# A change to a kernel

A Trainium2 kernel in raw Bass. Each change is traced through the code before it is run; then its result is given, and at the end why.

## The inputs

From the reference program:

~~~python
D_MODEL = 2048
BATCH = 1
SEQ = 256
DEPTH = 2
CHUNK = 64
Q_BLOCK = 128
FOX_HEAD_DIM = 128
FOX_HEADS = D_MODEL // (2 * FOX_HEAD_DIM)
FOX_WIDTH = FOX_HEADS * FOX_HEAD_DIM
CONV_CHANNELS = D_MODEL - FOX_WIDTH
CONV_WIDTH = 31
IN0_WIDTH = 3 * FOX_WIDTH + FOX_HEADS + 2 * CONV_CHANNELS
GDN_HEAD_DIM = 128
GDN_QK_HEADS = D_MODEL // GDN_HEAD_DIM
GDN_V_HEADS = 2 * GDN_QK_HEADS
GDN_QK_WIDTH = GDN_QK_HEADS * GDN_HEAD_DIM
GDN_V_WIDTH = GDN_V_HEADS * GDN_HEAD_DIM
GDN_QKV_WIDTH = 2 * GDN_QK_WIDTH + GDN_V_WIDTH
SHORT_CONV = 4
IN1_WIDTH = GDN_QKV_WIDTH + GDN_V_WIDTH + 2 * GDN_V_HEADS
D_FF = -(-8 * D_MODEL // (3 * 256)) * 256
N_EVEN = (DEPTH + 1) // 2
N_ODD = DEPTH // 2
NORM_EPS = 1e-6
kernel_name = "hybrid_fox_conformer_gdn_trunk"
~~~

The reference program's inputs, by name, type and shape:

~~~text
x: float32 [1, 256, 2048]
norm_mix0: float32 [1, 2048]
w_in0: float32 [1, 2048, 5128]
fgate_bias0: float32 [1, 8]
conv_w0: float32 [1, 31, 1024]
conv_b0: float32 [1, 1024]
conv_ln_g0: float32 [1, 1024]
conv_ln_b0: float32 [1, 1024]
w_out0: float32 [1, 2048, 2048]
norm_mix1: float32 [1, 2048]
w_in1: float32 [1, 2048, 12352]
short_conv1: float32 [1, 4, 8192]
a_log1: float32 [1, 32]
dt_bias1: float32 [1, 32]
o_norm1: float32 [1, 128]
w_out1: float32 [1, 4096, 2048]
norm_ffn: float32 [2, 2048]
w_gate: float32 [2, 2048, 5632]
w_up: float32 [2, 2048, 5632]
w_down: float32 [2, 5632, 2048]
final_norm: float32 [2048]
~~~

## The kernel

This version passes the check below. Parts that the changes do not touch are left out, as marked.

~~~python
import math
from contextlib import ExitStack
import concourse.bass as bass
from concourse import mybir
F32 = mybir.dt.float32
F32R = mybir.dt.float32r
BF16 = mybir.dt.bfloat16
ALU = mybir.AluOpType
ACT = mybir.ActivationFunctionType
AX = mybir.AxisListType
P = 128
T = 256
TT = T // P
D = 2048
KT = D // P
GW = 512
GM = GW // P
# ... lines 18 to 24 left out
GLU_COL = F_COL + HEADS0
# ... lines 26 to 29 left out
SV = V_HEADS // SETS
BA_COL = 12288
DFF = 5632
G_MIX0, G_MIX1, G_FFN0, G_FFN1, G_FINAL = 0, 16, 32, 48, 64
CB, LG, LB, ON, NVEC = 80, 88, 96, 104, 105
NORM_COL = (G_MIX0, G_FFN0, G_MIX1, G_FFN1, G_FINAL)
class Group:
    def __init__(self, w, col, rhs, kind, kc=4, row=0, step=0, at=0, norm=None, k0=0):
        self.w, self.col, self.rhs, self.kind = w, col, rhs, kind
        self.kc, self.row, self.step, self.at, self.norm, self.k0 = kc, row, step, at, norm, k0
# ... lines 40 to 68 left out
def plan():
# ... lines 70 to 88 left out
    segs = [Segment("glu", 2, [Group("in0", GLU_COL, "x", "glu_val", step=GW, norm=0),
# ... lines 90 to 99 left out
    at = resid = pair = scaled = conv = silu = summed = 0
# ... lines 101 to 109 left out
        s.resid, s.pair = resid, pair
# ... lines 111 to 114 left out
def trunk(nc, x, norm_mix0, w_in0, fgate_bias0, conv_w0, conv_b0, conv_ln_g0, conv_ln_b0, w_out0,
# ... lines 116 to 122 left out
    segs = plan()
# ... lines 124 to 126 left out
    n_groups = sum(s.n * len(s.groups) for s in segs)
    ctx = ExitStack()
    with ctx:
# ... lines 130 to 134 left out
        def sb(name, shape, dt=F32, at=None):
            size = 2 if dt == BF16 else 4
            for s in shape[1:]:
                size *= s
            if at is None:
                at = region((size + 31) // 32 * 32)
            return nc.alloc_sbuf_tensor_at(name, shape, dt, offset=base + at)
# ... lines 142 to 150 left out
        xT = sb("xT", [P, KT, T], at=r_at)
# ... lines 152 to 155 left out
        gt = sb("gt", [P, GM, T], at=ut_at + 4096)
        tmp = sb("tmp", [P, 2, T])
        sq_acc = sb("sq_acc", [P, T])
        sq_one = sb("sq_one", [P, T])
        rms = sb("rms", [P, T])
        rstd = sb("rstd", [P, T])
        ident = sb("ident", [P, P])
        ones = sb("ones", [P, P])
        triu = sb("triu", [P, P])
        mask_fox = sb("mask_fox", [P, P])
        vec = sb("vec", [P, NVEC])
# ... lines 167 to 169 left out
        bias = sb("bias", [P, 72])
        eps = sb("eps", [P, 4])
        small = sb("small", [P, 2, 64])
        rms_c = sb("rms_c", [P, TT])
        rstd_c = sb("rstd_c", [P, TT])
        h1 = h_at + 32768
        qT = sb("qT", [P, HEADS0, T], at=h1)
        kT = sb("kT", [P, HEADS0, T], at=h1 + 8192)
        v_tok = sb("v_tok", [P, HEADS0, TT, P], at=h1 + 16384)
        ncT = sb("ncT", [HEADS0, T], at=h1 + 24576)
        logf = sb("logf", [P, TT, HEADS0], at=h1 + 25600)
        cq = sb("cq", [P, TT, HEADS0], at=h1 + 25664)
        mx = sb("mx", [P, 2, TT], at=h1 + 25728)
        rsum = sb("rsum", [P, 2, TT], at=h1 + 25760)
        rinv = sb("rinv", [P, 2, TT], at=h1 + 25792)
        sp = [sb(f"sp{n}", [P, 64], at=h1 + 28672 + 256 * n) for n in range(8)]
        u_pad = sb("u_pad", [P, CT, CONV_W - 1 + T], at=h_at + 16384)
        u_sq = sb("u_sq", [P, CT, T], at=x_at)
        prod = sb("prod", [P, 2, CT - CONV_DVE, T], at=ut_at)
        conv = sb("conv", [P, CT, T], at=xn_at)
# ... lines 190 to 195 stand in the diff
        wsm_s = sb("wsm_s", [P, KT, P], F32R, at=h1 + 20480)
        qk_in = sb("qk_in", [P, 2, SQ, T], at=h_at)
        ys = sb("ys", [P, SQ, T], at=h_at + 4096)
# ... lines 199 to 225 left out
        ctx.enter_context(nc.sbuf_tensor("arena", [P, top[0] // 4], F32))
        acc = ctx.enter_context(nc.psum_tensor("acc", [P, GM, GW], F32))
        aux = [ctx.enter_context(nc.psum_tensor(f"aux{n}", [P, 512], F32)) for n in range(4)]
        def sem(name):
            return ctx.enter_context(nc.semaphore(name))
        raw_in = [sem(f"raw_in{n}") for n in range(NCH)]
        hi_ready, lo_ready, w_used = sem("hi_ready"), sem("lo_ready"), sem("w_used")
        acc_ready, tmp_ready, acc_free = sem("acc_ready"), sem("tmp_ready"), sem("acc_free")
        const_in, x_in, const_step, const_pe, const_cp = (sem(n) for n in
            ("const_in", "x_in", "const_step", "const_pe", "const_cp"))
        x_trans, x_copied = sem("x_trans"), sem("x_copied")
        resid_added, sq_made, sq_added = sem("resid_added"), sem("sq_made"), sem("sq_added")
        ss_ready, rms_ready, rstd_ready = sem("ss_ready"), sem("rms_ready"), sem("rstd_ready")
        xn_ready, xsh_ready, xs_ready = sem("xn_ready"), sem("xsh_ready"), sem("xs_ready")
        gate_silu, h_prod, h_hi, h_ready = sem("gate_silu"), sem("h_prod"), sem("h_hi"), sem("h_ready")
        wsm_in, wsm_hi, wsm_lo, wsm_mm = [sem(f"wsm_in{n}") for n in range(2)], sem("wsm_hi"), sem("wsm_lo"), sem("wsm_mm")
        sp_dve, sp_act = sem("sp_dve"), sem("sp_act")
        fox_pe0, fox_cp = sem("fox_pe0"), sem("fox_cp")
        glu_sig, glu_made, conv_step = sem("glu_sig"), sem("glu_made"), sem("conv_step")
        conv_start, conv_act, conv_added = sem("conv_start"), sem("conv_act"), sem("conv_added")
        ln_pe, ln_dve, ln_act = sem("ln_pe"), sem("ln_dve"), sem("ln_act")
        fx_scores, fx_turned, fx_out = sem("fx_scores"), sem("fx_turned"), sem("fx_out")
        fx_biased, fx_masked, fx_max, fx_exp = sem("fx_biased"), sem("fx_masked"), sem("fx_max"), sem("fx_exp")
        fx_recip, fx_normed, fx_copied = sem("fx_recip"), sem("fx_normed"), sem("fx_copied")
        fx_hi, fx_lo, ln_hi, ln_lo = sem("fx_hi"), sem("fx_lo"), sem("ln_hi"), sem("ln_lo")
        gg_pe, gg_dve, gg_act = sem("gg_pe"), sem("gg_dve"), sem("gg_act")
        sc_step, conv_silu = sem("sc_step"), sem("conv_silu")
        l2_act, l2_pe, l2_dve = sem("l2_act"), sem("l2_pe"), sem("l2_dve")
        gd_pe = [sem(f"gd_pe{a}") for a in range(SQ)]
        gd_dve = [sem(f"gd_dve{a}") for a in range(SQ)]
        gd_act = [sem(f"gd_act{a}") for a in range(SQ)]
        gd_pool, inv_dve, rms_o = sem("gd_pool"), sem("inv_dve"), sem("rms_o")
        rows_out, rows_in = sem("rows_out"), sem("rows_in")
        ld_out, ld_in, xd_out, xd_in = sem("ld_out"), sem("ld_in"), sem("xd_out"), sem("xd_in")
        pool_mark, act_mark = sem("pool_mark"), sem("act_mark")
# ... lines 261 to 267 stand in the diff
            before = None
            for s in segs:
                last = len(s.groups) - 1
# ... lines 271 to 298 left out
        def resid_no(here):
            return here.s.resid + (here.g.at if here.s.name == "in1_last" else here.i)
# ... lines 301 to 309 left out
        def diag8(t):
            return t[:].rearrange("p (d r) -> p d r", d=4)[:, :, 0:256].rearrange("p d (j c) -> p d j c", c=32)
        def square(t, r, c, n):
# ... lines 313 to 325 stand in the diff
                for c in range(NCH):
                    if not is_first(G):
                        sp_e.wait_ge(lo_ready, 8 * G + 2 * c - 6)
                    r0 = g.row + c * g.kc * P
# ... lines 330 to 339 stand in the diff
            steps = [0]
            def link(ins):
                steps[0] += 1
                ins.then_inc(const_step, 1)
                pool.wait_ge(const_step, steps[0])
# ... lines 345 to 347 left out
            link(pool.memset(ident[:], 0.0))
            select(ident[:], [[-1, P]], 0, 1, fill=1.0, op=ALU.not_equal)
            link(pool.memset(ones[:], 1.0))
            link(pool.memset(triu[:], 1.0))
            select(triu[:], [[1, P]], 0, -1)
            link(pool.memset(mask_fox[:], 0.0))
            select(mask_fox[:], [[-1, P]], 0, 1, fill=NEG)
# ... lines 355 to 370 stand in the diff
            def post(here):
                s, i, g, G = here.s, here.i, here.g, here.G
                if g.kind == "resid":
                    R = resid_no(here)
                    for m in range(GM):
                        pool.wait_ge(acc_free, 4 * G + m + 1)
                        apart(pool)
                        row = resid_row(here, m)
                        nc.gpsimd.tensor_tensor(row, row, ut[:, m], ALU.add).then_inc(resid_added, 1)
                    if g.norm is not None:
                        for m in range(GM):
                            n = 16 * g.norm + 4 * i + m
                            pool.wait_ge(resid_added, 4 * R + m + 1)
                            pool.wait_ge(sq_added, n)
                            apart(pool)
                            row = resid_row(here, m)
                            nc.gpsimd.tensor_tensor(sq_one[:], row, row, ALU.mult).then_inc(sq_made, 1)
                            pool.wait_ge(sq_made, n + 1)
                            nc.gpsimd.tensor_tensor(sq_acc[:], sq_acc[:], sq_one[:], ALU.add).then_inc(sq_added, 1)
                if g.kind == "glu_gate":
                    pool.wait_ge(glu_sig, i + 1)
                    nc.gpsimd.tensor_tensor(u_pad[:, 4 * i:4 * i + 4, CONV_W - 1:], gt[:], ut[:],
                                            ALU.mult).then_inc(glu_made, 1)
                if g.kind == "up":
# ... lines 395 to 397 left out
                    nc.gpsimd.tensor_tensor(ut[:], gt[:], ut[:], ALU.mult).then_inc(h_prod, 1)
# ... lines 399 to 408 left out
            def visit(here, before, kc):
# ... lines 410 to 414 left out
                if here.starts and g.kind == "resid" and g.norm is not None:
                    pool.wait_ge(ss_ready, g.norm)
                    pool.memset(sq_acc[:], 0.0).then_inc(sq_zeroed, 1)
                    pool.wait_ge(sq_zeroed, g.norm)
# ... lines 419 to 447 left out
        def scalar_program(act):
            def split_hi(G, c, kc, h):
                if kc == 1 and h == 1:
                    return
                act.wait_ge(raw_in[c], 16 * G + 16)
                if not (isinstance(G, int) and G == 0 and c < 2):
                    if c == 1:
                        act.wait_ge(acc_ready, 4 * G)
                    else:
                        act.wait_ge(w_used, 3 * G + (c - 1 if c else 0))
                k = slice(0, min(2, kc)) if h == 0 else slice(2, kc)
                nc.scalar.activation(w_hi[:, c % 2, k], raw[:, c, k], ACT.Copy).then_inc(hi_ready, 2 if kc == 1 else 1)
            def sums(G, m):
                act.wait_ge(acc_ready, 4 * G + m + 1)
                if not (is_first(G) and m < 2):
                    act.wait_ge(acc_free, 4 * G + m - 1)
                nc.scalar.activation(tmp[:, m % 2], acc[:, m, T:2 * T], ACT.Copy).then_inc(tmp_ready, 1)
            def values(here, m):
                if m % 2:
# ... lines 467 to 469 left out
                    nc.scalar.activation(v_tok[:, 4 * here.i:4 * here.i + 4, t, :],
                                         acc[:, 2 * t, :].rearrange("p (h c) -> p h c", h=4), ACT.Copy,
                                         scale=rstd_c[:, t:t + 1]).then_inc(acc_free, 2)
            def post(here):
                s, i, g, G = here.s, here.i, here.g, here.G
                if g.kind == "gate":
                    act.wait_ge(scaled, here.scaled + 1)
                    nc.scalar.activation(gt[:], gt[:], ACT.Silu).then_inc(gate_silu, 1)
                if g.kind == "glu_gate":
                    act.wait_ge(scaled, here.scaled + 1)
                    nc.scalar.activation(gt[:], gt[:], ACT.Sigmoid).then_inc(glu_sig, 1)
                if g.kind == "resid" and g.norm in (1, 2, 3):
# ... lines 482 to 484 left out
                    nc.scalar.activation(xs[:, bass.ds(4 * i, 4), 0, :], xn[:, 0], ACT.Copy).then_inc(xsh_ready, 1)
            def og_upper(c0, count, src):
                for c in range(c0, c0 + count):
# ... lines 488 to 490 left out
                    nc.scalar.activation(dst[:, k:k + 4, 0, :], src[:, a:a + 4], ACT.Copy).then_inc(og_hi, 1)
            rows = [(norm_mix0, G_MIX0, 16), (norm_mix1, G_MIX1, 16), (norm_ffn, G_FFN0, 32),
                    (final_norm, G_FINAL, 16), (conv_b0, CB, 8), (conv_ln_g0, LG, 8), (conv_ln_b0, LB, 8),
                    (o_norm1, ON, 1)]
            for src, r, n in rows:
                flat = src if len(src.shape) == 1 else src.rearrange("a b -> (a b)")
                act.dma_start(vrow[r:r + n, 0, :], flat.rearrange("(a b) -> a b", b=P)).then_inc(const_in, 16)
            cw = conv_w0[0].rearrange("w (c p) -> (w c) p", p=P)
            act.dma_start(vrow[0:124, 1, :], cw[0:124]).then_inc(const_in, 16)
            act.dma_start(vrow[0:124, 2, :], cw[124:248]).then_inc(const_in, 16)
            sw = short_conv1[0].rearrange("w (c p) -> (w c) p", p=P)
            act.dma_start(vrow[:, 3, :], sw[0:128]).then_inc(const_in, 16)
            act.dma_start(vrow[:, 4, :], sw[128:256]).then_inc(const_in, 16)
            act.dma_start(brow[:, 0:8], fgate_bias0).then_inc(const_in, 16)
            act.dma_start(brow[:, 8:40], a_log1).then_inc(const_in, 16)
# ... lines 506 to 527 stand in the diff
                if s.name == "qkv" and i == 1 and b == 0:
                    steps[0] = fox_act(act)
                if s.name == "out0b" and here.starts:
# ... lines 531 to 544 left out
                for c in range(NCH):
                    def split(h):
                        if c < NCH - 1:
                            split_hi(G, c + 1, g.kc, h)
                        elif kc:
                            split_hi(G + 1, 0, kc, h)
# ... lines 551 to 554 left out
                    if c == 3 and before is not None and before.g.kind.startswith("gdn"):
                        silu_act(act, before)
                    if s.name == "in1_last" and b == 2 and c == 1:
                        act.wait_ge(og_back, 32)
# ... lines 559 to 565 stand in the diff
                        tick(steps)
                    if s.name == "qkv" and c < NCH - 1:
                        conv_taps_act(act, *ADDS(12 * i + 4 * b + c))
# ... lines 569 to 573 left out
                            conv_taps_act(act, *ADDS(12 * i + 4 * b + c))
                            tick(steps, WOVEN(s, i, c))
                if (s.deltanet and b == len(s.groups) - 1) or (s.name == "out0b" and here.starts):
# ... lines 577 to 588 stand in the diff
                    tick(steps)
                if m is not None:
                    sum_(m)
# ... lines 592 to 618 left out
        def norm_act(act, n):
            act.wait_ge(ss_ready, n + 1)
            nc.scalar.activation(rms[:], aux[0][:, 0:T], ACT.Sqrt, bias=eps[:, 0:1], scale=1.0 / D).then_inc(rms_ready, 1)
            nc.scalar.activation(rms_c[:], aux[0][:, T:T + TT], ACT.Sqrt, bias=eps[:, 0:1], scale=1.0 / D)\
                .then_inc(rms_ready, 1)
# ... lines 624 to 639 left out
        def small_act(act, which, n):
            act.wait_ge(wsm_in[which], 16)
            nc.scalar.activation(wsm_s[:, :, 0:n], wsm[:, :, 0:n], ACT.Copy).then_inc(wsm_hi, 1)
        def softplus_act(act, n):
            act.wait_ge(sp_dve, SPD * n + 3)
            nc.scalar.activation(sp[2][:], sp[1][:], ACT.Exp, scale=-1.0).then_inc(sp_act, 1)
            act.wait_ge(sp_dve, SPD * n + 4)
            nc.scalar.activation(sp[4][:], sp[3][:], ACT.Ln).then_inc(sp_act, 1)
        def fox_gate_act(act):
            act.wait_ge(fox_pe0, 1)
            nc.scalar.activation(ncT[:], aux[1][0:HEADS0, 0:T], ACT.Copy, scale=-math.sqrt(P)).then_inc(fox_cp, 1)
            nc.scalar.activation(cq[:].rearrange("p t h -> p (t h)"), aux[2][:, 0:16], ACT.Copy).then_inc(fox_cp, 1)
        def fox_act(act):
# ... lines 653 to 660 left out
            def turned(n):
                for p in range(2):
                    act.wait_ge(fx_turned, 2 * n + p + 1)
                    nc.scalar.activation(pT[:, p], aux[2 * p + 1][:, 0:384], ACT.Copy).then_inc(fx_copied, 1)
# ... lines 665 to 668 left out
            def ln_high(half):
                cs = slice(4 * half, 4 * half + 4)
                for c in range(4 * half, 4 * half + 4):
                    last = nc.scalar.activation(u_sq[:, c], conv[:, c], ACT.Silu, scale=vec[:, LG + c:LG + c + 1],
                                                bias=vec[:, LB + c:LB + c + 1])
# ... lines 674 to 701 left out
            for t in range(TT):
                last = nc.scalar.activation(rms[:, t * P:(t + 1) * P], aux[2 * t + 1][:, 384:512], ACT.Sqrt,
                                            bias=eps[:, 0:1], scale=1.0 / 1024)
# ... lines 705 to 730 left out
        def gdn_act(act, j):
# ... lines 732 to 735 left out
            for n in range(4):
# ... lines 737 to 739 left out
                nc.scalar.activation(qk_sq[:, n // 2, 2 * (n % 2):2 * (n % 2) + 2, :].rearrange("p a t -> p (a t)"),
                                     aux[n][:], ACT.Ln, bias=eps[:, 1:2] if q else eps[:, 0:1],
                                     scale=float(P) if q else 1.0).then_inc(l2_act, 1)
# ... lines 743 to 746 left out
            for h in range(SV):
# ... lines 748 to 750 left out
                row = bass.ds(SV * j + h, 1)
# ... lines 752 to 755 left out
            for h in range(SV):
# ... lines 757 to 759 left out
                row = bass.ds(SV * j + h, 1)
# ... lines 761 to 804 left out
        def vector_program(dve):
# ... lines 806 to 817 left out
            def room(here, before):
# ... lines 819 to 829 left out
                elif kind == "up":
                    if not (isinstance(i, int) and i + s.pair == 0):
                        dve.wait_ge(h_ready, s.pair + i)
                    dve.wait_ge(resid_added, 4 * s.resid)
                elif kind == "glu_val" and i:
                    dve.wait_ge(glu_made, i)
                elif kind.startswith("gdn"):
                    dve.wait_ge(resid_added, 4 * s.resid)
# ... lines 838 to 844 left out
            def gain_split(n, i):
                for k in range(4):
                    kt = 4 * i + k
# ... lines 848 to 854 left out
            def post(here):
# ... lines 856 to 858 left out
                if g.kind == "resid":
                    if g.norm in (1, 2, 3):
                        dve.wait_ge(resid_added, 4 * resid_no(here) + 4)
                        dve.wait_ge(xs_ready, 4 * g.norm + here.i)
                        gain_split(g.norm, here.i)
                    return
                dve.wait_ge(acc_free, 4 * here.G + 4)
# ... lines 866 to 875 left out
            def conv_step_of(here, q):
# ... lines 877 to 885 left out
                for m in range(2 * (q % 2), 2 * (q % 2) + 2):
# ... lines 887 to 889 left out
                    else:
                        last = nc.vector.scalar_tensor_tensor(gt[:, m, s:T], ut[:, m, 0:T - s], w, gt[:, m, s:T],
                                                              ALU.mult, ALU.add)
                last.then_inc(sc_step, 1)
            def long_conv(s, i, b, c):
                n = 4 * b + c
                if s.name == "glu" and i == 1:
                    conv_taps_dve(dve, *TAPS(n - 8))
                if s.name == "qkv":
                    n += 12 * i
                    conv_taps_dve(dve, *TAPS(n))
                    if n == 0:
                        conv_start_dve(dve)
                    if c < NCH - 1:
# ... lines 904 to 911 stand in the diff
                    kt = 4 * c + k
                    last = nc.vector.tensor_scalar(xn[:, c % 2, k], xT[:, kt], vec[:, G_MIX0 + kt:G_MIX0 + kt + 1], None,
                                                   ALU.mult)
# ... lines 915 to 921 left out
            def visit(here, before, kc):
# ... lines 923 to 936 left out
                for c in range(NCH):
# ... lines 938 to 946 left out
                    if c < NCH - 1 or not on:
                        split(1)
                    if s.name == "in1_last" and b == 2 and c == 1:
# ... lines 950 to 956 stand in the diff
                        tick(steps)
                    if c < NCH - 1:
                        long_conv(s, i, b, c)
# ... lines 960 to 983 left out
                if (s.deltanet and b == len(s.groups) - 1) or (s.name == "out0b" and here.starts):
                    for _ in steps[0]:
# ... lines 986 to 1011 stand in the diff
                                    xs[:, 4 * c:4 * c + 4, 0, :].bitcast(F32), ALU.subtract).then_inc(xs_ready, 1)
        def norm_dve(dve, n):
            dve.wait_ge(rms_ready, 2 * n + 2)
            nc.vector.reciprocal(rstd[:], rms[:]).then_inc(rstd_ready, 1)
            nc.vector.reciprocal(rstd_c[:], rms_c[:]).then_inc(rstd_ready, 1)
            dve.wait_ge(rstd_ready, 2 * n + 2)
        def narrow_dve(dve, here, c):
            n = here.G - here.s.first
            if here.s.name == "glu":
# ... lines 1021 to 1042 left out
        def fox_gate_dve(dve):
# ... lines 1044 to 1048 left out
            def link(ins):
                steps[0] += 1
                ins.then_inc(sp_dve, 1)
                dve.wait_ge(sp_dve, steps[0])
# ... lines 1053 to 1058 left out
            nc.vector.tensor_tensor(s0, ps[:, :, 0], s0, ALU.add).then_inc(fg_tmp, 1)
            dve.wait_ge(fg_tmp, 1)
            nc.vector.tensor_tensor(s0, s0, rstd_c[:].unsqueeze(2).to_broadcast([P, TT, HEADS0]), ALU.mult).then_inc(fg_tmp, 1)
            dve.wait_ge(fg_tmp, 2)
            nc.vector.tensor_tensor(s0, s0, fb, ALU.add).then_inc(fg_tmp, 1)
# ... lines 1064 to 1080 left out
        def gates_dve1(dve):
            z, az, e, u, ln, d, m, r = (t[:] for t in sp)
            ps = aux[3][:, 0:256].rearrange("p (t two n) -> p t two n", t=TT, two=2)
            nc.vector.tensor_tensor(small[:], ps[:, :, 0], small[:], ALU.add).then_inc(fg_tmp, 1)
# ... lines 1085 to 1089 left out
            def link(ins):
                steps[0] += 1
                ins.then_inc(sp_dve, 1)
                dve.wait_ge(sp_dve, steps[0])
# ... lines 1094 to 1127 left out
        def conv_taps_act(act, lo, hi):
            if lo == 0 and hi:
                act.wait_ge(glu_made, 2)
            for k in range(lo + 1, hi + 1):
                if k > 2:
                    act.wait_ge(conv_added, k - 2)
                for m in range(CT - CONV_DVE):
                    ct = CONV_DVE + m
                    last = nc.scalar.activation(prod[:, k % 2, m], u_pad[:, ct, k:k + T], ACT.Copy,
                                                scale=conv_w[:, k, ct:ct + 1])
# ... lines 1138 to 1232 left out
        def gdn_dve(dve, j):
# ... lines 1234 to 1239 left out
            for a in range(SQ):
# ... lines 1241 to 1243 left out
                for b in range(2):
                    h = 2 * a + b
                    row = bass.ds(SV * j + h, 1)
# ... lines 1247 to 1317 left out
        def invert(dve, j):
            done = [0]
            def link(ins):
                done[0] += 1
                ins.then_inc(inv_dve, 1)
# ... lines 1323 to 1343 left out
            def cols(m):
# ... lines 1345 to 1410 left out
        def gdn_pool(pool, j):
# ... lines 1412 to 1442 left out
            for half in range(2):
                pool.dma_start(Lb[64 * half:64 * half + 64, 0:1024], l_diag).then_inc(ld_in, 16)
# ... lines 1445 to 1462 left out
        def fox_pool(pool):
            for h in range(HEADS0):
                pool.wait_ge(fx_biased, h + 1)
                w = sc[:, h % 2].rearrange("p t (x c) -> p (t x) c", c=P)[:, 0:4:3, :]
                pool.affine_select(out=w, in_=w, compare_op=ALU.is_ge, fill=NEG, base=0,
# ... lines 1468 to 1475 stand in the diff
            tr(aux[2][:, 0:128], vrow[:, 3, :], ident[:]).then_inc(const_pe, 1)
# ... lines 1477 to 1490 stand in the diff
                for t in range(TT):
                    last = mm(aux[0][:, T + t:T + t + 1], sq_acc[:, t * P:(t + 1) * P], ones[:, 0:1], start=True, stop=True)
                last.then_inc(ss_ready, 1)
            def narrow(which, n):
                pe.wait_ge(wsm_lo, which + 1)
                for t in range(TT):
                    o = aux[3][:, 2 * n * t:2 * n * (t + 1)]
                    for k in range(KT):
                        fr = slice(t * P, (t + 1) * P)
                        mm(o, xs[:, k, 0, fr], wsm_s[:, k, 0:2 * n], start=k == 0, stop=k == KT - 1,
                           skip_group_check=True)
                        last = mm(o[:, 0:n], xs[:, k, 1, fr], wsm_s[:, k, 0:n], start=False, stop=k == KT - 1,
                                  skip_group_check=True)
                last.then_inc(wsm_mm, 1)
            pe.wait_ge(const_step, N_CONST)
            pe.wait_ge(const_cp, 4)
            steps = [iter(())]
            def values(here, c):
                G = here.G
                for low, tokens in V_QUARTER if c < NCH - 1 else V_LAST:
# ... lines 1511 to 1513 left out
                    for t, k, h in ((t, k, h) for t in tokens for k in range(4) for h in range(1 if low else 2)):
                        kk = 4 * c + k
                        if kk == 0 and h == 0 and not low:
                            pe.wait_ge(acc_free, 4 * G + 2 * t - 3)
# ... lines 1518 to 1524 left out
            def visit(here, before, kc_):
# ... lines 1526 to 1534 left out
                for c in range(NCH):
                    pe.wait_ge(hi_ready, 8 * G + 2 * c + 2)
                    if s.name in NORMED and here.starts:
                        pe.wait_ge(xs_ready, 4 * g.norm + c + 1)
# ... lines 1539 to 1553 left out
                    for low, rows in QUARTER if c < NCH - 1 else LAST_QUARTER:
                        if low:
                            pe.wait_ge(lo_ready, 8 * G + 2 * c + 2)
                        for n, (m, k) in enumerate((m, k) for m in rows for k in range(g.kc)):
                            if c == 0 and not low and k == 0:
                                if is_first(G):
                                    pe.wait_ge(x_copied, KT)
                                else:
                                    pe.wait_ge(acc_free, 4 * G + m - 3)
                            kk = g.kc * c + k
                            end = kk == NCH * g.kc - 1
                            cols = slice(m * P, (m + 1) * P)
                            if low:
                                last = mm(acc[:, m, T:2 * T], w_lo[:, c % 2, k, cols], r[:, kk, 0], start=False,
# ... lines 1568 to 1570 left out
                                elif c < NCH - 1 and (m, k) == (GM - 1, g.kc - 1):
                                    last.then_inc(w_used, 1)
                            else:
                                mm(acc[:, m, :], w_hi[:, c % 2, k, cols], r[:, kk], start=kk == 0, stop=end,
# ... lines 1575 to 1581 stand in the diff
                n = G - s.first
                if s.name == "glu" and n == 0:
                    narrow(0, HEADS0)
                if s.name == "glu" and n == 1:
                    pe.wait_ge(fox_lf, 1)
                    for t in range(TT):
                        o = aux[2][:, 8 * t:8 * t + 8]
                        for q in range(t + 1):
                            w = triu if q == t else ones
# ... lines 1591 to 1599 left out
                if s.name == "in1_first" and n == 1:
# ... lines 1601 to 1603 left out
                    mm(aux[2][:, 0:V_HEADS], ones[:], gate_g[:, 0], start=True, stop=True).then_inc(gg_pe, 1)
                    for t in range(TT):
                        mm(aux[3][0:V_HEADS, t * P:(t + 1) * P], gate_g[:, t], triu[:], start=True, stop=True)
                    mm(aux[3][0:V_HEADS, 2 * P:2 * P + 1], gate_g[:, 0], ones[:, 0:1], start=True, stop=True)\
                        .then_inc(gg_pe, 1)
                if s.deltanet and b == len(s.groups) - 1:
# ... lines 1610 to 1624 stand in the diff
        def fox_pe(pe, mm, tr):
            clock, qkv = [0], seg_of["qkv"][0]
            def scores(n):
                pe.wait_ge(scaled, qkv.scaled + (2 if n < 2 else 4))
                pe.wait_ge(fox_cp, 2)
                for p in range(2):
                    h = 2 * n + p
                    sel = ident[0:HEADS0, h:h + 1].to_broadcast([HEADS0, P])
# ... lines 1633 to 1647 left out
            def outputs(n):
                pe.wait_ge(acc_free, 4 * (qkv.first + (3 if n < 2 else 6)))
# ... lines 1650 to 1688 left out
        def gdn_pe(pe, mm, tr, j):
            clock = [0]
            def fr(t):
# ... lines 1692 to 1815 left out
NORMED = ("glu", "gu0", "in1_first")
# ... lines 1817 to 1834 left out
N_CONST_PE = 3
# ... lines 1836 to 1868 left out
~~~

## The check

Each version is built for the chip and then run in the instruction-level simulator with its race detector on. The run must end, and the outputs must be finite and agree with the reference within bounds. A version can fail by a data race, a semaphore race, a deadlock, NaN or inf, wrong values, a read of memory that it has not written, or a refusal by the build. The simulator fills memory that was never written with NaN and refuses most reads of bytes that still belong to an earlier tile.

## Change 1, to the kernel above

~~~diff
--- before.py
+++ after.py
@@ -190,6 +190,8 @@
         sc = sb("sc", [P, 2, 2, T])
         pT = sb("pT", [P, 2, 384], at=h1 + 28672)
         stage = sb("stage", [P, TT, D], at=h1)
+        sq_all = sb("sq_all", [P, KT * T], at=h1)
+        xg = sb("xg", [P, KT, T], at=h1 + 16384)
         vrow = sb("vrow", [P, 5, P], at=h_at)
         brow = sb("brow", [1, 72], at=h_at + 4096)
         wsm = sb("wsm", [P, KT, 64], at=h1 + 16384)
@@ -261,7 +263,10 @@
         fg_tmp, fox_lf = sem("fg_tmp"), sem("fox_lf")
         og_saved, og_back, scaled = sem("og_saved"), sem("og_back"), sem("scaled")
         og_hi, og_ready, sq_zeroed = sem("og_hi"), sem("og_ready"), sem("sq_zeroed")
-        y_made, y_pe, y_out, out_sent = sem("y_made"), sem("y_pe"), sem("y_out"), sem("out_sent")
+        y_pe, y_out, out_sent = sem("y_pe"), [sem(f"y_out{t}") for t in range(TT)], sem("out_sent")
+        x_half, sq_tiles, sq_tree = sem("x_half"), sem("sq_tiles"), sem("sq_tree")
+        xg_made, xg_last, y_sq, y_ss, y_rms, y_rstd = (sem(n) for n in
+            ("xg_made", "xg_last", "y_sq", "y_ss", "y_rms", "y_rstd"))
         def rhs_of(g):
             return {"x": xs, "h0": hs[0], "h1": hs[1]}[g.rhs][:, g.k0:]
         def walk(eng, visit, peel_first=True):
@@ -313,13 +318,19 @@
             return t[:, 0:1024].rearrange("p (j c) -> p j c", c=32)[:, r:r + n, c:c + n]
         def tiles(t, a):
             return t[:, 2 * a:2 * a + 2].rearrange("p b t c -> p (b t) c")
+        def y_bank(g, t):
+            return aux[2 * g + t][:] if g < 2 else acc[:, 2 * g - 4 + t, :]
+        def NORM_AT(s):
+            return 2 if s.name == "glu" else 1
         def tick(steps, n=1):
             for _ in range(n):
                 next(steps[0], None)
         def is_first(G):
             return isinstance(G, int) and G == 0
         def sync_program(sp_e):
-            sp_e.dma_start(stage[:], x.rearrange("o (t p) d -> p (o t) d", p=P)).then_inc(x_in, 16)
+            for half, landed in enumerate((x_half, x_in)):
+                cols = slice(half * D // 2, (half + 1) * D // 2)
+                sp_e.dma_start(stage[:, :, cols], x[0, :, cols].rearrange("(t p) d -> p t d", p=P)).then_inc(landed, 16)
             def load(here, before, kc):
                 g, G = here.g, here.G
                 w = weights[g.w]
@@ -330,10 +341,10 @@
                     col = bass.ds(g.col + g.step * here.i, GW)
                     sp_e.dma_start(raw[:, c, 0:g.kc], w[r0:r0 + g.kc * P, col].rearrange("(k p) n -> p k n", p=P))\
                         .then_inc(raw_in[c], 16)
-            sp_e.wait_ge(const_in, 16 * 15)
+            sp_e.wait_ge(x_half, 16)
             walk(sp_e, load, peel_first=False)
             for t in range(TT):
-                sp_e.wait_ge(y_out, 15 + t)
+                sp_e.wait_ge(y_out[t], 4)
                 sp_e.dma_start(out[0, t * P:(t + 1) * P, :], stage[:, t]).then_inc(out_sent, 16)
             sp_e.wait_ge(out_sent, 16 * TT)
         def pool_program(pool):
@@ -355,16 +366,7 @@
             for n, v in enumerate((EPS, P * EPS)):
                 link(pool.memset(eps[:, n:n + 1], v))
             assert steps[0] == N_CONST, steps[0]
-            pool.wait_ge(const_pe, 6)
             link(pool.memset(u_pad[:, :, 0:CONV_W - 1], 0.0))
-            link(pool.memset(sq_acc[:], 0.0))
-            for k in range(KT):
-                pool.wait_ge(x_copied, k + 1)
-                if k:
-                    pool.wait_ge(sq_added, k)
-                nc.gpsimd.tensor_tensor(sq_one[:], xT[:, k], xT[:, k], ALU.mult).then_inc(sq_made, 1)
-                pool.wait_ge(sq_made, k + 1)
-                nc.gpsimd.tensor_tensor(sq_acc[:], sq_acc[:], sq_one[:], ALU.add).then_inc(sq_added, 1)
             def resid_row(here, m):
                 t0 = 4 * (here.g.at if here.s.name == "in1_last" else here.i)
                 return xT[:, bass.ds(t0 + m, 1), :].rearrange("p a t -> p (a t)")
@@ -506,22 +508,27 @@
             act.dma_start(brow[:, 40:72], dt_bias1).then_inc(const_in, 16)
             act.dma_start(wsm[:, :, 0:HEADS0], w_in0[0, :, F_COL:F_COL + HEADS0]
                            .rearrange("(k p) n -> p k n", p=P)).then_inc(wsm_in[0], 16)
+            def x_copy(k):
+                act.wait_ge(x_trans, k // 2 + 1)
+                for h in range(2):
+                    nc.scalar.activation(xT[:, k + h], acc[:, (k // 2) % 4, h * T:(h + 1) * T], ACT.Copy)\
+                        .then_inc(x_copied, 1)
+            for k in range(0, 8, 2):
+                x_copy(k)
             act.wait_ge(const_pe, 6)
             nc.scalar.activation(vec[:], aux[0][:, 0:NVEC], ACT.Copy).then_inc(const_cp, 1)
             nc.scalar.activation(conv_w[:].rearrange("p w c -> p (w c)"), aux[1][:, 0:248], ACT.Copy).then_inc(const_cp, 1)
             nc.scalar.activation(short_w[:].rearrange("p w c -> p (w c)"), aux[2][:, 0:256], ACT.Copy).then_inc(const_cp, 1)
             nc.scalar.activation(bias[:], aux[3][:, 0:72], ACT.Copy).then_inc(const_cp, 1)
-            for k in range(0, KT, 2):
-                act.wait_ge(x_trans, k // 2 + 1)
-                for h in range(2):
-                    nc.scalar.activation(xT[:, k + h], acc[:, (k // 2) % 4, h * T:(h + 1) * T], ACT.Copy)\
-                        .then_inc(x_copied, 1)
+            for k in range(8, KT, 2):
+                x_copy(k)
             act.wait_ge(const_step, N_CONST)
             for c in range(4):
                 act.wait_ge(xn_ready, c + 1)
                 nc.scalar.activation(xs[:, 4 * c:4 * c + 4, 0, :], xn[:, c % 2], ACT.Copy).then_inc(xsh_ready, 1)
-            split_hi(0, 0, 4, 0)
-            split_hi(0, 0, 4, 1)
+                if c == 1:
+                    split_hi(0, 0, 4, 0)
+                    split_hi(0, 0, 4, 1)
             steps = [iter(())]
             def visit(here, before, kc):
                 s, i, b, g, G = here.s, here.i, here.b, here.g, here.G
@@ -559,7 +566,17 @@
                         og_upper(2, 2, qk_old)
                     if c == 0 and before is not None:
                         post(before)
-                    if here.starts and c == 1 and g.norm is not None and g.kind != "resid" and s.name in NORMED:
+                    if s.name == "glu" and here.starts and c == 0:
+                        for half in range(2):
+                            nc.scalar.activation(sq_all[:, half * 2048:(half + 1) * 2048],
+                                                 xT[:, 8 * half:8 * half + 8].rearrange("p k t -> p (k t)"), ACT.Square)\
+                                .then_inc(sq_tiles, 1)
+                    if s is segs[-1] and isinstance(i, int) and i == s.n - 1 and c:
+                        act.wait_ge(resid_added, 4 * (s.resid + c))
+                        for k in range(4 * c - 4, 4 * c):
+                            last = nc.scalar.activation(xg[:, k], xT[:, k], ACT.Copy, scale=vec[:, G_FINAL + k:G_FINAL + k + 1])
+                        last.then_inc(xg_made, 1)
+                    if here.starts and c == NORM_AT(s) and g.norm is not None and g.kind != "resid" and s.name in NORMED:
                         norm_act(act, g.norm)
                     narrow_act(act, here, c)
                     if WOVEN(s, i, c):
@@ -577,12 +594,13 @@
                     for _ in steps[0]:
                         pass
             walk(act, visit)
-            norm_act(act, 4)
-            for k in range(KT // 2):
-                act.wait_ge(y_pe, k + 1)
-                for t in range(TT):
-                    nc.scalar.activation(stage[:, t, k * T:(k + 1) * T], aux[(2 * k + t) % 4][:, 0:T], ACT.Copy)\
-                        .then_inc(y_out, 1)
+            act.wait_ge(y_ss, 1)
+            nc.scalar.activation(rms_c[:], acc[:, 3, 0:TT], ACT.Sqrt, bias=eps[:, 0:1], scale=1.0 / D).then_inc(y_rms, 1)
+            act.wait_ge(y_rstd, 1)
+            for g in range(4):
+                act.wait_ge(y_pe, 2 * g + 1)
+                nc.scalar.activation(stage[:, 0, g * GW:(g + 1) * GW], y_bank(g, 0), ACT.Copy, scale=rstd_c[:, 0:1])\
+                    .then_inc(y_out[0], 1)
         def in_turn(steps, on, sum_, split):
             for n, m in enumerate((0, None, 1, None, 2, 3)):
                 if on and n in (0, 1, 3, 4):
@@ -904,8 +922,8 @@
                         conv_adds_dve(dve, *ADDS(n))
             dve.wait_ge(const_step, N_CONST)
             dve.wait_ge(const_cp, 4)
-            dve.wait_ge(x_copied, KT)
             for c in range(4):
+                dve.wait_ge(x_copied, 4 * c + 4)
                 if c >= 2:
                     dve.wait_ge(xs_ready, c - 1)
                 for k in range(4):
@@ -950,7 +968,15 @@
                         og_lower(2, 2, qk_old)
                     if c == 0 and before is not None:
                         post(before)
-                    if here.starts and c == 1 and s.name in NORMED:
+                    if s.name == "glu" and here.starts and c == 0:
+                        dve.wait_ge(sq_tiles, 2)
+                        for n in (2048, 1024, 512):
+                            dve.wait_ge(sq_tree, (2048, 1024, 512).index(n))
+                            nc.vector.tensor_tensor(sq_all[:, 0:n], sq_all[:, 0:n], sq_all[:, n:2 * n], ALU.add)\
+                                .then_inc(sq_tree, 1)
+                        dve.wait_ge(sq_tree, 3)
+                        nc.vector.tensor_tensor(sq_acc[:], sq_all[:, 0:T], sq_all[:, T:2 * T], ALU.add).then_inc(sq_added, KT)
+                    if here.starts and c == NORM_AT(s) and s.name in NORMED:
                         norm_dve(dve, g.norm)
                     narrow_dve(dve, here, c)
                     if WOVEN(s, i, c):
@@ -986,26 +1012,24 @@
                         pass
             here = walk(dve, visit)
             R, i = resid_no(here), here.i
-            dve.wait_ge(sq_added, 16 * 4 + 4 * i)
             for m in range(GM):
                 row = xT[:, 4 * i + m]
                 dve.wait_ge(acc_free, 4 * here.G + m + 1)
                 nc.vector.tensor_tensor(row, row, ut[:, m], ALU.add).then_inc(resid_added, 1)
+            dve.wait_ge(resid_added, 4 * R + 4)
+            last_rows = xT[:, 4 * i:4 * i + 4]
+            nc.vector.tensor_tensor(gt[:], last_rows, last_rows, ALU.mult).then_inc(y_sq, 1)
             for m in range(GM):
-                row, n = xT[:, 4 * i + m], 16 * 4 + 4 * i + m
-                one = tmp[:, m % 2]
-                dve.wait_ge(resid_added, 4 * R + m + 1)
-                nc.vector.tensor_tensor(one, row, row, ALU.mult).then_inc(sq_made, 1)
-                dve.wait_ge(sq_made, n + 1)
-                dve.wait_ge(sq_added, n)
-                nc.vector.tensor_tensor(sq_acc[:], sq_acc[:], one, ALU.add).then_inc(sq_added, 1)
-            norm_dve(dve, 4)
-            for c in range(4):
-                for k in range(4):
-                    kt = 4 * c + k
-                    last = nc.vector.scalar_tensor_tensor(xT[:, kt], xT[:, kt], vec[:, G_FINAL + kt:G_FINAL + kt + 1],
-                                                          rstd[:], ALU.mult, ALU.mult)
-                last.then_inc(y_made, 1)
+                k = 4 * i + m
+                last = nc.vector.tensor_scalar(xg[:, k], xT[:, k], vec[:, G_FINAL + k:G_FINAL + k + 1], None, ALU.mult)
+            last.then_inc(xg_last, 1)
+            dve.wait_ge(y_rms, 1)
+            nc.vector.reciprocal(rstd_c[:], rms_c[:]).then_inc(y_rstd, 1)
+            dve.wait_ge(y_rstd, 1)
+            for g in range(4):
+                dve.wait_ge(y_pe, 2 * g + 2)
+                nc.vector.tensor_scalar(stage[:, 1, g * GW:(g + 1) * GW], y_bank(g, 1), rstd_c[:, 1:2], None, ALU.mult)\
+                    .then_inc(y_out[1], 1)
         def first_lower(dve, c):
             dve.wait_ge(xsh_ready, c + 1)
             nc.vector.tensor_tensor(xs[:, 4 * c:4 * c + 4, 1, :], xn[:, c % 2],
@@ -1468,8 +1492,19 @@
                                    pattern=[[0, TT], [-1, P]], channel_multiplier=1).then_inc(fx_masked, 1)
         def tensor_program(pe):
             mm, tr = nc.tensor.matmul, nc.tensor.transpose
+            def x_turn(k):
+                if k >= 8:
+                    pe.wait_ge(x_copied, k - 6)
+                for h in range(2):
+                    for t in range(TT):
+                        last = tr(acc[:, (k // 2) % 4, h * T + t * P:h * T + (t + 1) * P],
+                                  stage[:, t, (k + h) * P:(k + h + 1) * P], ident[:])
+                last.then_inc(x_trans, 1)
+            pe.wait_ge(const_step, N_CONST_PE)
+            pe.wait_ge(x_half, 16)
+            for k in range(0, 8, 2):
+                x_turn(k)
             pe.wait_ge(const_in, 16 * 15)
-            pe.wait_ge(const_step, N_CONST_PE)
             tr(aux[0][:, 0:NVEC], vrow[0:NVEC, 0, :], ident[0:NVEC, 0:NVEC]).then_inc(const_pe, 1)
             tr(aux[1][:, 0:124], vrow[0:124, 1, :], ident[0:124, 0:124]).then_inc(const_pe, 1)
             tr(aux[1][:, 124:248], vrow[0:124, 2, :], ident[0:124, 0:124]).then_inc(const_pe, 1)
@@ -1477,14 +1512,8 @@
             tr(aux[2][:, 128:256], vrow[:, 4, :], ident[:]).then_inc(const_pe, 1)
             mm(aux[3][:, 0:72], ones[0:1, :], brow[:], start=True, stop=True).then_inc(const_pe, 1)
             pe.wait_ge(x_in, 16)
-            for k in range(0, KT, 2):
-                if k >= 8:
-                    pe.wait_ge(x_copied, k - 6)
-                for h in range(2):
-                    for t in range(TT):
-                        last = tr(acc[:, (k // 2) % 4, h * T + t * P:h * T + (t + 1) * P],
-                                  stage[:, t, (k + h) * P:(k + h + 1) * P], ident[:])
-                last.then_inc(x_trans, 1)
+            for k in range(8, KT, 2):
+                x_turn(k)
             def norm(n):
                 pe.wait_ge(sq_added, 16 * n + 16)
                 mm(aux[0][:, 0:T], ones[:], sq_acc[:], start=True, stop=True)
@@ -1575,7 +1604,7 @@
                                    skip_group_check=True)
                             if s.deltanet and n % 8 in ((7,) if low else (3, 7)):
                                 tick(steps)
-                    if s.name in NORMED and here.starts and c == 1:
+                    if s.name in NORMED and here.starts and c == NORM_AT(s):
                         norm(g.norm)
                     if s.name == "qkv" and WOVEN(s, i, c):
                         tick(steps)
@@ -1610,15 +1639,28 @@
                     for _ in steps[0]:
                         pass
             walk(pe, visit)
-            norm(4)
-            for k in range(KT // 2):
-                pe.wait_ge(y_made, k // 2 + 1)
-                if k >= 2:
-                    pe.wait_ge(y_out, 2 * k - 2)
+            def y_turn(g):
                 for t in range(TT):
-                    for h in range(2):
-                        last = tr(aux[(2 * k + t) % 4][:, h * P:(h + 1) * P], xT[:, 2 * k + h, t * P:(t + 1) * P], ident[:])
-                last.then_inc(y_pe, 1)
+                    if (g, t) == (3, 1):
+                        pe.wait_ge(y_rms, 1)
+                    for q in range(4):
+                        last = tr(y_bank(g, t)[:, q * P:(q + 1) * P], xg[:, 4 * g + q, t * P:(t + 1) * P], ident[:])
+                    last.then_inc(y_pe, 1)
+            for g in range(3):
+                pe.wait_ge(xg_made, g + 1)
+                if g == 2:
+                    pe.wait_ge(acc_free, 4 * n_groups)
+                y_turn(g)
+            pe.wait_ge(sq_added, 16 * 4 + 12)
+            pe.wait_ge(y_sq, 1)
+            for t in range(TT):
+                fr = slice(t * P, (t + 1) * P)
+                mm(acc[:, 3, t:t + 1], sq_acc[:, fr], ones[:, 0:1], start=True, stop=False)
+                for m in range(GM):
+                    last = mm(acc[:, 3, t:t + 1], gt[:, m, fr], ones[:, 0:1], start=False, stop=m == GM - 1)
+            last.then_inc(y_ss, 1)
+            pe.wait_ge(xg_last, 1)
+            y_turn(3)
         def DOWN_NEEDS(s, g):
             layer_pairs = 0 if s.resid < 16 else 11
             return layer_pairs + min(11, 4 * (g.at + 1))
~~~

### Trace

1. The diff in order.
- SBUF: `sq_all` at h1 and `xg` at h1+16384.
- Semaphores: `y_made` goes. `y_out` becomes a list, and `x_half`, `sq_tiles`, `sq_tree`, `xg_made`, `xg_last` and the `y_*` set are new.
- Helpers `y_bank` and `NORM_AT`.
- Sync: x arrives in two column halves, the weight loads wait on `x_half` instead of `const_in`, and the stores wait on `y_out[t]` at 4.
- Pool: the `const_pe` wait, the `sq_acc` memset and the 16-trip squares loop go.
- Scalar: `x_copy` is split around the constant copies, `split_hi(0, 0, ...)` moves to c == 1, two `Square` instructions and the `xg` copies are added, and the tail is new.
- Vector: waits are per chunk, a tree sum feeds `sq_acc`, and the tail is new.
- Tensor: `x_turn` is split, the norm point is `NORM_AT`, and the tail is new (transposes of `xg`, row sums in acc bank 3).

2. Does each x half arrive before it is read? Tiles k = 0, 2, 4, 6 read columns 0 to 1023 of `stage` after `x_half` reaches 16. Tiles 8 to 14 read 1024 to 2047 after `x_in` reaches 16. Each DMA has its own semaphore, which is what the Trainium skill's DMA page asks for, since only the full 16 means landed. This closes.

3. Do the split turns and copies keep the acc banks apart? The bank is (k // 2) % 4. k=8 takes bank 0 and waits `x_copied` >= 2, so tiles 0 and 1 are out. k=14 takes bank 3 and waits 8, so tiles 6 and 7 are out. ScalarE copies tiles 0 to 7, waits `const_pe` 6, then continues. TensorE turns 0 to 7, does the six constant steps, then continues. The two orders match, so no cycle arises here.

4. The sync wait on `const_in` is gone. Could a weight load now land on `vrow`, `brow` or `wsm`? The placement of `raw` is left out. The old wait covered only the arrival of those rows and not their reads by TensorE, so it never protected against an overlap. On the printed lines nothing new is exposed.

5. `u_pad` is memset without the `const_pe` wait. Its bytes are h_at+16384 to h_at+25535 (8 * 286 * 4 = 9152). `vrow` is h_at to h_at+2559 and `brow` begins at h_at+4096. They are disjoint. The extra `const_step` increment comes after N_CONST, and every wait is a `wait_ge`. TensorE's N_CONST_PE = 3 is met by the ident memset, its select and the ones memset, whose order is unchanged.

6. `sq_all` is 4096 * 4 = 16384 bytes, h1 to h1+16384, exactly the bytes of `stage`. ScalarE writes it after passing `x_trans` >= 8, which TensorE's last read of `stage` raises. `wsm` starts at h1+16384 and is clear. ScalarE reads its own `xT` writes with no direct wait, but it has passed `xn_ready` >= 4, and VectorE raised that only after `x_copied` >= 16. This orders it.

7. The tree: n=2048 needs `sq_tiles` 2, n=1024 waits `sq_tree` 1, n=512 waits 2, and the last add waits 3. Each add has two SBUF inputs on the same partitions. The result goes to `sq_acc` with `then_inc(sq_added, KT)`, so `sq_added` becomes 16. TensorE's `norm(0)` waits `16 * 0 + 16` = 16 and now runs at c == 2. The norm act and norm dve move to c == 2 too. This closes, and `sq_acc` needs no memset first because the final add overwrites it.

8. What went with the removed Pool loop? It raised two semaphores, sixteen times each: `.then_inc(sq_made, 1)` and `.then_inc(sq_added, 1)`. The 16 of `sq_added` are replaced by KT. Is the 16 of `sq_made` replaced? The new producers raise `sq_tiles`, `sq_tree` and `sq_added`. No added line raises `sq_made`. The old VectorE tail that also raised it is deleted.

9. Who still waits on `sq_made`? Pool's `post`, untouched:
`n = 16 * g.norm + 4 * i + m`,
`nc.gpsimd.tensor_tensor(sq_one[:], row, row, ALU.mult).then_inc(sq_made, 1)`,
`pool.wait_ge(sq_made, n + 1)`.
First trip, norm 1, i=0, m=0: n = 16. `pool.wait_ge(sq_added, 16)` passes with the tree's 16. The multiply raises `sq_made` from 0 to 1. The next wait asks for 17.

10. Could another increment bring it to 17? In the version before, the prologue left exactly 16 and this multiply made 17. Its own waits, `k + 1` in the prologue and `n + 1` here, fit Pool as the only source up to norm 4. The old tail added further ones with `wait_ge(sq_made, n + 1)` at n = 64 onward, the same unbroken count: 16 for each of norms 0 to 3, then 64 more. An unseen producer would have been needless there. After the change a middle trip would ask for 16 * 2 + 4 + 0 + 1 = 37 against 21 raised, always 16 short. Pool cannot pass the first.

11. What hangs behind it? Pool executes its queue in order, so the add into `sq_acc` never issues and `sq_added` stays at 16. TensorE's `norm(1)` at the start of gu0 waits `sq_added` >= 32, so `ss_ready` never reaches 2, and `norm_act` and `norm_dve` stall. Pool's later `resid_added` increments also never come.

12. The tail, briefly. `y_bank` gives aux 0 to 3 for g 0 and 1, acc banks 0 and 1 for g = 2, acc banks 2 and 3 for g = 3. The row sums sit in acc bank 3 and the (3, 1) turn waits `y_rms`, so ScalarE has read them. Its last `sq_added` wait is 76 = 64 + 12, matching Pool's twelve for norm 4. These are sound as printed but lie behind the stall.

13. Weighing: the prologue's new accesses are ordered by the waits quoted above, so no race is expected before the first residual norm. The missing sixteen increments of `sq_made` are independent of schedule, and Pool should stop at a wait for 17 with the count at 1. The forecast is a deadlock.

Verdict before the run: it deadlocks (chance of passing: 3 in 100).

### Result

The version deadlocked.

~~~text
DeadlockException: Deadlock detected!
simulate(): machine quiescent with 6 timeline(s) still parked — deadlock:
  Core 0: PL waits for an instruction of its own.
  The program has branches, so an instruction said to be still to come may never run.
  Core 0: PL is stuck at I-1463 (TensorTensor, kernel.py:391): sq_made (Sem118) is 1 and must be >= 17. PL I-1459 (TensorTensor, kernel.py:389) adds 1 on each pass of its loop, and PL is stuck in that loop at I-1463; 35 more instructions would add to it.
  Core 0: DVE is stuck at I-8536 (RegisterAlu, just before kernel.py:866): resid_added (Sem117) is 4 and must be >= 8. PL I-1404 (TensorTensor, kernel.py:381) adds 1 on each pass of its loop, and PL is stuck in that loop at I-1463; 95 more instructions would add to it.
  Core 0: PE is stuck at I-15166 (EventSemaphore, just before kernel.py:1603): hi_ready (Sem104) is 100 and must be >= 102. ACT I-3635 (Activation, kernel.py:461) adds 1 on each pass of its loop, and ACT is stuck in that loop at I-3642; 517 more instructions would add to it.
  Core 0: SP is stuck at I-25681 (FusedRegOps, just before kernel.py:342): lo_ready (Sem105) is 100 and must be >= 102. DVE I-8523 (TensorTensor, kernel.py:829) adds 1 on each pass of its loop, and DVE is stuck in that loop at I-8536; 517 more instructions would add to it.
  Core 0: ACT is stuck at I-3642 (EventSemaphore, just before kernel.py:487): xn_ready (Sem123) is 5 and must be >= 6. DVE I-8581 (TensorScalarPtr, kernel.py:866) adds 1 on each pass of its loop, and DVE is stuck in that loop at I-8536; 6 more instructions would add to it.
~~~

## Trying a fix

Steps 8 to 10 found this fault. The message's PL line is the wait `pool.wait_ge(sq_made, n + 1)` at n = 16: `sq_made` is 1 and 17 is asked. The repair drops the removed sixteen from that wait, the only printed one left on `sq_made`.

~~~diff
--- before.py
+++ after.py
@@ -388,5 +388,5 @@
                             row = resid_row(here, m)
                             nc.gpsimd.tensor_tensor(sq_one[:], row, row, ALU.mult).then_inc(sq_made, 1)
-                            pool.wait_ge(sq_made, n + 1)
+                            pool.wait_ge(sq_made, n - 15)
                             nc.gpsimd.tensor_tensor(sq_acc[:], sq_acc[:], sq_one[:], ALU.add).then_inc(sq_added, 1)
                 if g.kind == "glu_gate":
~~~

The first wait now asks for 1 and the sixteenth for 16; norm 4 ends at 60 with twelve Pool trips. Each still waits for the multiply just before it, so `sq_one` stays ordered. The `sq_added` waits keep their base of 16 from KT. The main risk is a second fault in the tail, which the stall hid: `xg` overlapping a live operand, or `resid_added` raised by two engines. Left-out waits likely order both. Chance of passing: 82 in 100.

The patched version passed the check.

The run confirms that the stall is gone and that nothing behind it fails; the patched version was not run on a chip. The patch cures the fault, keeps the whole change and gives up no overlap. The forecast's main risk, the tail, did not show. Its "Left-out waits likely order both" is a guess at left-out lines: the pass shows that the simulator found no fault there, and not which waits order those accesses. No other printed wait needs the same mending.

## Why change 1 failed

A wait for a cumulative count must leave out increments that no longer exist. The term 16 * g.norm in `n` included sixteen from Pool's prologue loop, which raised two semaphores on each trip. Before the change they made `n + 1` exactly the count after `post`'s own multiply. `then_inc(sq_added, KT)` keeps that base for `sq_added` alone.

A chip would hang too (not run): the wait is unsatisfiable by the code's own counts, and the Trainium skill's page "Debugging Trainium Hangs" names such waits as a cause of hangs.

The trace in hindsight. The forecast of a deadlock was right. Steps 8 and 9 decided it.

Step 10 miscounts the old total: "then 64 more". Norms 0 to 3 gave 64, and norm 4 adds 16: Pool's twelve, then four from the VectorE tail. Those four lie at n = 76 to 79, where the step says "at n = 64 onward".

Step 11 says "`norm_act` and `norm_dve` stall". The message shows neither reached for norm 1: DVE stops earlier at `resid_added`, 4 against 8, a path that the step's last sentence does touch. TensorE does not reach `norm(1)` either, since it stops at `hi_ready`, 100 against 102.

Step 4 counts `wsm` among the rows whose arrival the old wait covered. The fifteen `const_in` DMAs fill only `vrow` and `brow`, while `wsm` raises `wsm_in[0]`. Its "it never protected against an overlap" holds for TensorE's reads, though the old wait did order the landing of `vrow` and `brow` before the weight loads. That step rests on the left-out placement of `raw`.

The patched version keeps the changes of steps 2 to 7 and 12, and its pass settles those doubts for the simulator only.

To carry over. When a change removes a block that raised several cumulative semaphores, list each one and recompute every surviving wait whose threshold includes the removed increments; replacing the count of one says nothing of its partner.
